# A change to a kernel

A Trainium2 kernel in raw Bass. Each change is traced through the code before it is run; then its result is given, and at the end why.

## The inputs

From the reference program:

~~~python
D_MODEL = 1024
BATCH = 1
SEQ = 512
DEPTH = 1
DEC_BATCH = 8
DEC_SEQ = 1
PAST_LEN = 4096
PAGE_SIZE = 128
A_WIDTH = D_MODEL
A_GROUPS = 8
A_GROUP_DIM = A_WIDTH // A_GROUPS
A_CHUNK = 128
B_DK = 128
B_DV = 128
B_HEADS = D_MODEL // B_DV
B_QK = B_HEADS * B_DK
B_V = B_HEADS * B_DV
C_QKV = 2 * B_QK + B_V
B_CONV = 4
B_CHUNK = 64
N_MEM = 256
M_HEADS = 4
M_HEAD_DIM = D_MODEL // M_HEADS
M_Q = M_HEADS * M_HEAD_DIM
N_GROUPS = 4
EXP_PER_GROUP = 8
N_EXPERTS = N_GROUPS * EXP_PER_GROUP
TOP_K = 2
D_EXPERT = 512
EPS = 1e-6
PROJ_SIZES = (A_WIDTH, A_WIDTH, C_QKV, B_V, B_HEADS, B_HEADS, M_Q, 3 * D_MODEL)
PROJ_WIDTH = 2 * A_WIDTH + C_QKV + B_V + 2 * B_HEADS + M_Q + 3 * D_MODEL
kernel_name = 'hybrid_gmlp_gdn_memxattn_hiermoe_step'
F32 = jnp.float32
~~~

The reference program's inputs, by name, type and shape:

~~~text
x_prompt: float32 [1, 512, 1024]
x_sample: float32 [8, 1, 1024]
mem_prompt: float32 [1, 256, 1024]
cache_mem_k: float32 [1, 8, 256, 4, 256]
cache_mem_v: float32 [1, 8, 256, 4, 256]
state_gdn: float32 [1, 8, 8, 128, 128]
state_conv: float32 [1, 8, 3, 3072]
norm_mix: float32 [1, 1024]
w_in: float32 [1, 1024, 10256]
b_gate: float32 [1, 3072]
w_s: float32 [1, 8, 128, 128]
b_s: float32 [1, 8, 128]
norm_a_v: float32 [1, 1024]
w_conv: float32 [1, 4, 3072]
a_log: float32 [1, 8]
dt_bias: float32 [1, 8]
norm_gdn_out: float32 [1, 128]
norm_mem: float32 [1, 1024]
w_mem_kv: float32 [1, 1024, 2048]
w_o: float32 [1, 1024, 1024]
norm_ffn: float32 [1, 1024]
w_router_group: float32 [1, 1024, 4]
b_router_group: float32 [1, 4]
w_router_expert: float32 [1, 1024, 32]
b_router_expert: float32 [1, 32]
w_exp_gate: float32 [1, 4, 8, 1024, 512]
w_exp_up: float32 [1, 4, 8, 1024, 512]
w_exp_down: float32 [1, 4, 8, 512, 1024]
norm_final: float32 [1024]
~~~

## The kernel

This version passes the check below. Parts that the changes do not touch are left out, as marked.

~~~python
from contextlib import ExitStack
import numpy as np
import concourse.bass as bass
from concourse import mybir
F32 = mybir.dt.float32
F32R = mybir.dt.float32r
BF16 = mybir.dt.bfloat16
I32 = mybir.dt.int32
ALU = mybir.AluOpType
ACT = mybir.ActivationFunctionType
AX = mybir.AxisListType
D = 1024
SEQ = 512
# ... lines 14 to 17 left out
NM = 256
NH = 8
MH = 4
CH = 128
NCH = SEQ // CH
# ... lines 23 to 55 left out
def make_constants():
# ... lines 57 to 65 left out
    def below(s):
        return (p // (2 * s) == f // (2 * s)) & (p // s % 2 == 1) & (f // s % 2 == 0)
    put("merge", below(32))
# ... lines 69 to 81 left out
SLOT = [NH + h for h in range(NH)] + list(range(NH)) + [2 * NH + h for h in range(NH)]
# ... lines 83 to 94 left out
def make_schedule():
    after = {}
    def put(j, *events):
        after.setdefault((j, 1 if j >= QKV_TILE else 0), []).extend(events)
    def gap(g, *events):
        after.setdefault((GB_TILE + g // 4, g % 4), []).extend(events)
# ... lines 101 to 125 left out
    for c in range(NCH):
        put(69 + 2 * c, ("kk", 2 * c), ("kk", 2 * c + 1))
        put(71 + 2 * c, ("a32", c))
    put(73, ("conv_s", 0))
    put(74, ("ln", 1))
    after.setdefault((75, 0), []).extend([("l2_s",), ("sd_prep",)])
    put(76, ("rows", 1))
    after.setdefault((77, 0), []).append(("sd_bcast",))
# ... lines 134 to 143 stand in the diff
    gap(8, ("turn_v", 3))
    gap(9, ("kq", 0), ("kq", 1))
    gap(10, ("s_norm",))
    gap(11, ("mt4", 0))
    gap(13, ("tx4", 0))
    gap(15, ("mt5", 0), ("tk", 0))
    gap(17, ("tx5", 0), ("t_load", 1))
    at = 19
    for c in range(NCH):
        n = c + 1
        steps = [[("ks", c), ("qs", c)], [("ot", c - 1)]] if c else []
        if n < NCH:
            loads = ([("m_load", c + 2)], [("t_load", c + 2)]) if c + 2 < NCH else ([], [])
# ... lines 157 to 160 left out
        for s in steps:
            gap(at, *s)
            at += 1
    gap(46, ("st_zero",))
    gap(57, ("ot", NCH - 1))
    gap(63, ("tile", WO_TILE, 0, 2))
    for h, g in enumerate((62, 62, 63, 63, 63, 63, 63, 63)):
        gap(g, ("fin", h))
    gap(63, ("fin_end",), ("tile", WO_TILE, 1, 2), ("tile", WO_TILE + 1, 0, 1))
# ... lines 170 to 193 left out
CHAIN = ("ks", "qs", "tr", "ss", "au", "mt4", "tx4", "mt5", "tk", "tx5", "ot", "turn_v")
# ... lines 195 to 199 left out
    return (ev[0],) if ev[0] in SESSION else ev
# ... lines 201 to 213 left out
def mm_at(ev, hh=None):
    return MM_FROM[ev] + (1 if ev[0] not in CHAIN or hh == 0 else 2)
def free_at(ev, hh=None):
    return FREE_FROM[ev] + (1 if ev[0] not in CHAIN or hh == 0 else 2)
PAIRS = [_e for _e in SCHEDULE if _e[0] in ("kk", "kq")]
def pair_at(ev):
# ... lines 220 to 226 stand in the diff
    with ctx:
        def sem(name):
            return ctx.enter_context(nc.semaphore(name))
# ... lines 230 to 318 left out
        m_t = [place(f"m_t{i}", [128, NH, 128], "X", 1024 * i) for i in range(2)]
        a32 = place("a32", [128, 32, 32], "X")
        inv = place("inv", [128, 32, 32], "X", 1024)
# ... lines 322 to 328 left out
        inv_t = place("inv_t", [128, 32, 32], "ZG", 3072)
        inv_s = place("inv_s", [128, 256], "MKV", 3072)
# ... lines 331 to 337 left out
        t_up = [place(f"t_up{i}", [128, NH, 128], "CQ", 1024 * i) for i in range(2)]
        t_lo = place("t_lo", [128, NH, 128], "CQ", 2048)
# ... lines 340 to 416 left out
        m_rows = nc.dram_tensor("m_rows", (NCH * NH, 128, 128), F32).ap()
        inv_rows = nc.dram_tensor("inv_rows", (2, 128, 32, 32), F32).ap()
# ... lines 419 to 423 left out
        mem_loaded, ws_loaded = sem("mem_loaded"), sem("ws_loaded")
# ... lines 425 to 450 left out
        rows_split, rows_exp = sem("rows_split"), sem("rows_exp")
        mask_ready = sem("mask_ready")
        e_mm, e_exp, kk_out = sem("e_mm"), sem("e_exp"), sem("kk_out")
# ... lines 454 to 459 stand in the diff
        fin_m, fin_hi, fin_lo = (sem(n) for n in ("fin_m", "fin_hi", "fin_lo"))
        sn_done = sem("sn_done")
        s_q_ready = sem("s_q_ready")
        sd_rhs, sd_u, sd_o, sd_new = (sem(n) for n in ("sd_rhs", "sd_u", "sd_o", "sd_new"))
# ... lines 464 to 490 left out
        slots_added, last_mm, tok_sum = sem("slots_added"), sem("last_rows_mm"), sem("tok_sum")
        tok_scaled, out_turned, fin_done, rank_moved = (sem(n) for n in (
            "tok_scaled", "out_turned", "fin_done", "rank_moved"))
# ... lines 494 to 499 stand in the diff
            eng.wait_ge(psum_free[tile_unit(j)], tiles_on_unit(tile_unit(j), j) + 1)
        def mmed(eng, ev, hh=None):
            eng.wait_ge(side_mm, mm_at(ev, hh))
        def freed(eng, ev, hh=None):
# ... lines 504 to 512 left out
        def _(sp):
# ... lines 514 to 571 left out
            def load_second():
# ... lines 573 to 579 left out
                sp.wait_ge(half_mm, 2)
                for i in range(2):
                    sp.dma_start(e_down[i][:, 0:nf], pair("w_down", 2 + i, 1)[:, 0, 0:nf]).then_inc(ed_loaded[i], 16)
                sp.wait_ge(y_mm, 2)
# ... lines 584 to 597 stand in the diff
            sp.dma_start(consts[:], a["consts"]).then_inc(const_in, 16)
            sp.dma_start(params[:], a["params"]).then_inc(const_in, 16)
            load_block(0)
            load_block(1)
            sp.dma_start(mem[:], a["mem_t"].rearrange("p (k n) -> p k n", k=KD)).then_inc(mem_loaded, 16)
            sp.dma_start(ws_t[:], a["ws_t"].rearrange("p (k n) -> p k n", k=NH)).then_inc(ws_loaded, 16)
            sp.dma_start(bs_row[:], a["bs"].rearrange("p (k n) -> p k n", k=NH).to_broadcast([BIAS_ROWS, NH, CH]))\
                .then_inc(ws_loaded, 16)
            load_block(2)
            for ev in SCHEDULE:
# ... lines 608 to 651 left out
                elif e == "kk":
# ... lines 653 to 655 left out
                    sp.dma_start(m_rows[4 * n:4 * n + 4].rearrange("h j i -> j h i"), stage[:, hs, :])\
                        .then_inc(mt_stored, 16)
                elif e == "a32":
                    c = ev[1]
                    sp.wait_ge(mt_stored, 32 * (c + 1))
                    for b in range(4):
                        sp.dma_start(a32[32 * b + NH * c:32 * b + NH * c + NH],
                                     m_rows[NH * c:NH * c + NH, 32 * b:32 * b + 32, 32 * b:32 * b + 32])\
# ... lines 664 to 667 left out
                elif ev == ("conv_s", 1):
                    sp.wait_ge(ext_ready, 24)
                    sp.dma_start(o["conv_s"].rearrange("p (t j b) -> p t j b", t=24, j=3), ext[:, :, 1:4, :])\
                        .then_inc(out_conv, 16)
                    sp.dma_start(o["conv_p"].rearrange("p (t j) -> p t j", t=24), convp[:]).then_inc(out_conv, 16)
# ... lines 673 to 692 stand in the diff
                        .then_inc(xres_loaded, 16)
                elif ev == ("au", NCH - 1):
                    freed(sp, ("ss", NCH - 1))
# ... lines 696 to 741 left out
        def _(pe):
# ... lines 743 to 762 left out
            def tile(j, part, parts):
# ... lines 764 to 822 left out
                for k in range(KD * part // parts, KD * (part + 1) // parts):
                    if first:
                        pe.wait_ge(h_lo, need - KD + k + 1)
                    for q, (w_, x_) in enumerate(((w1, xh), (w1, xl), (w2, xh))):
                        for dst, ts in moving:
                            last = mm(dst, w_[:, k, cs], x_[:, k, ts],
# ... lines 829 to 844 left out
            def pair_mm(ev):
# ... lines 846 to 851 left out
                mm(decay, ident_b[:], mask_b[:, w:w + 1, :].to_broadcast([128, 4, 128]), start=True, stop=False)
                for u in range(4):
                    at = c * NH + 4 * hh + u
                    last = mm(decay[:, u, :], pick_b[:, at:at + 1].to_broadcast([96, 128]), rows_b[:, w, :],
# ... lines 856 to 883 left out
            def solve_u(c):
                def fn(hh, out):
                    freed(pe, ("ks", c) if c else ("turn_v", 0), hh)
                    freed(pe, ("tx5", c), hh)
                    return four(out, lambda u: t_up[c % 2][:, 4 * hh + u, :], lambda u: v_(c, 4 * hh + u))
                each(("tr", c), fn)
            def state_step(c):
                def fn(hh, out):
                    freed(pe, ("tr", c), hh)
                    freed(pe, ("tk", c), hh)
                    return four(out, lambda u: m_t[c % 2][:, 4 * hh + u, :], lambda u: v_(c, 4 * hh + u))
# ... lines 895 to 901 left out
            def merge_first(n):
                def fn(hh, out):
                    for u in range(4):
                        h = 4 * hh + u
                        last = mm(out[:, u, 0:64].rearrange("p (a n) -> p a n", a=2), m_t[n % 2][:, h, :],
# ... lines 907 to 913 stand in the diff
                up = t_up[n % 2]
                def fn(hh, out):
                    freed(pe, ("mt4", n), hh)
                    for u in range(4):
                        h = 4 * hh + u
                        mm(out[:, u, 0:32], up[:, h, :], x_mid[:, h, 0:32], start=True, stop=True)
                        last = mm(out[:, u, 64:128].rearrange("p (a n) -> p a n", a=2), x_mid[:, h, :],
# ... lines 921 to 926 stand in the diff
                    freed(pe, ("tx4", n), hh)
                    for u in range(4):
                        h = 4 * hh + u
                        last = mm(out[64:128, u, 0:64], m_t[n % 2][0:64, h, 64:128], t_lo[0:64, h, 0:64],
# ... lines 931 to 933 left out
            def merge_second_apply(n):
                def fn(hh, out):
                    freed(pe, ("mt5", n), hh)
                    for u in range(4):
                        h = 4 * hh + u
                        last = mm(out[0:64, u, 0:64], t_lo[64:128, h, 0:64], t_up[n % 2][64:128, h, 64:128],
# ... lines 940 to 944 left out
            def turn_v(c):
                pe.wait_ge(conv_silu, 3 * NH)
                each(("turn_v", c), lambda hh, out: turned(out, lambda u: v_(c, 4 * hh + u)))
# ... lines 948 to 976 left out
            def own(t):
# ... lines 978 to 981 left out
            def experts(n, first_of=None, last_of=None):
# ... lines 983 to 1010 left out
                else:
                    pe.wait_ge(oh_ready, last_of + 1)
                    own(0)
# ... lines 1014 to 1020 left out
                else:
                    own(1)
# ... lines 1023 to 1058 left out
            chain = {"ks": k_on_state, "qs": q_on_state, "tr": solve_u, "ss": state_step, "au": a_on_u, "mt4": merge_first,
                     "tx4": merge_first_apply, "mt5": merge_second, "tx5": merge_second_apply, "tk": turn_k,
                     "turn_v": turn_v, "ot": turn_o}
            pe.wait_ge(const_in, 32)
            for ev in SCHEDULE:
# ... lines 1064 to 1159 left out
                elif e == "p_score":
# ... lines 1161 to 1165 left out
                    for c in range(NCH):
                        dst = side[:, c // 2, (c % 2) * NM:(c % 2 + 1) * NM]
# ... lines 1168 to 1238 left out
                elif e in ("sd_ktok", "sd_utok"):
                    side = begin(ev)
                    if e == "sd_utok":
                        pe.wait_ge(sd_u, 1)
# ... lines 1243 to 1319 left out
                elif e == "final":
# ... lines 1321 to 1339 left out
                    own(2)
# ... lines 1341 to 1343 left out
                    own(3)
# ... lines 1345 to 1347 left out
                    own(4)
# ... lines 1349 to 1353 left out
        def _(act):
# ... lines 1355 to 1365 left out
            def squares(dst, src, done):
                for k in range(KD):
                    fn(dst[:, k, :], src[:, k, :], ACT.Square).then_inc(done, 1)
            def root_mean(ps, n, w):
                dst = rstd[:, 0:w].rearrange("p (a n) -> p a n", a=2)
                link(fn(dst, ps[:, :, 0:w // 2], ACT.Ln, bias=const("eps"), scale=1.0 / n))
# ... lines 1372 to 1374 left out
            def tile(j, part, parts):
# ... lines 1376 to 1385 left out
                if what in ("av", "au"):
                    act.wait_ge(tile_mm, j + 1)
                    dst = av if what == "av" else au
                    fn(whole(dst[:, t, :]), ps, ACT.Gelu_apprx_tanh).then_inc(free, 1)
                elif what in ("ga", "gc"):
                    act.wait_ge(tile_mm, j + 1)
                    fn(ps, ps, ACT.Sigmoid, bias=param("b_gate", t + (16 if what == "gc" else 0)))\
                        .then_inc(tile_act, 1)
                elif what == "gb":
                    act.wait_ge(tile_mm, j + 1)
                    mmed(act, ("sd_state", 1))
                    if t >= 5:
                        act.wait_ge(inv_stored, 32)
                    fn(whole(zg[:, t, :]), ps, ACT.Sigmoid, bias=param("b_gate", t + 8)).then_inc(free, 1)
                elif what == "z":
                    act.wait_ge(tile_mm, j + 1)
                    fn(ps, ps, ACT.Silu).then_inc(tile_act, 1)
                elif what == "qkv":
                    act.wait_ge(tile_mm, j + 1)
                    act.wait_ge(conv_zero, 1)
# ... lines 1406 to 1419 left out
            def decay(ev):
# ... lines 1421 to 1431 left out
                dst = stage if ev[0] == "kk" else a_t
                for u in range(4):
                    h = 4 * hh + u
                    last = fn(dst[:, h, :], bank(ev, 1)[:, u, :], ACT.Exp, bias=col_g[:, c, h:h + 1])
# ... lines 1436 to 1443 left out
            for ev in SCHEDULE:
# ... lines 1445 to 1461 left out
                elif e == "m_sumsq":
                    act.wait_ge(mem_loaded, 16)
# ... lines 1464 to 1535 left out
                elif e == "conv_s":
                    if ev[1]:
                        silu_of(23)
                    own = (slice(0, 2 * NH), slice(2 * NH, 3 * NH))[ev[1]]
                    act.wait_ge(convs_sum, ev[1] + 1)
                    fn(qkv[:, own, SEQ:T], cvs_sum[:, own], ACT.Silu).then_inc(convs_silu, 1)
                    if ev[1] == 0:
                        act.wait_ge(convs_silu, 1)
                        fn(s_sq[:], qkv[:, own, SEQ:T], ACT.Square).then_inc(s_sq_ready, 1)
# ... lines 1545 to 1549 left out
                elif e == "turn_v":
# ... lines 1551 to 1570 left out
                elif e == "mt5":
                    for out, hh, hs in halves(ev):
                        fn(t_lo[64:128, hs, 0:64], out[64:128, :, 0:64], ACT.Copy).then_inc(side_free[UNIT[ev]], 1)
# ... lines 1574 to 1598 left out
                elif e in ("sd_ktok", "sd_utok"):
                    dst = k_st if e == "sd_ktok" else u_st
# ... lines 1601 to 1603 left out
                    def rows_of_st(i):
                        return dst[32 * i:32 * i + NS].rearrange("p h n -> p (h n)").rearrange("p (a n) -> p a n", a=2)
# ... lines 1606 to 1682 left out
        def _(pool):
            tt = nc.gpsimd.tensor_tensor
            def x_lowest(n):
                pool.wait_ge(xp_mid, n + 1)
                tt(part_of(2, n), x_rest[n % 2][:], part_of(1, n), ALU.subtract).then_inc(xp_low, 1)
            pool.wait_ge(const_in, 32)
            for ev in SCHEDULE:
                e = ev[0]
                if e == "tile":
# ... lines 1692 to 1711 left out
                    elif what == "qkv":
# ... lines 1713 to 1717 left out
                        if 1 <= t <= 2 * NH:
# ... lines 1719 to 1721 left out
                            own = qkv[:, SLOT[t - 1], 0:SEQ]
                            tt(l2sq[(t - 1) % 2][:], own, own, ALU.mult).then_inc(l2_sq, 1)
# ... lines 1724 to 1730 left out
                elif e == "a_turn" and ev[1] == 0:
                    pool.wait_ge(ws_loaded, 32)
                    tt(ws_t[:], ws_t[:], const("triu").rearrange("p (o n) -> p o n", o=1)
                       .to_broadcast([128, NH, CH]), ALU.mult).then_inc(ws_masked, 1)
# ... lines 1735 to 1745 left out
                    tt(bs_rest[:], bs_row[:], bs_parts[:], ALU.subtract).then_inc(ws_masked, 1)
# ... lines 1747 to 1751 left out
                    tt(bs_rest[64:65], bs_rest[64:65], bs_parts[64:65], ALU.subtract).then_inc(ws_masked, 1)
                    pool.wait_ge(ws_masked, 10)
                    nc.gpsimd.tensor_copy(bs_parts[64:65], bs_rest[64:65]).then_inc(ws_masked, 1)
                elif e == "ba":
                    pool.wait_ge(small_hi, 1)
                    tt(w_ba_l[:], w_ba[:], w_ba_h[:].bitcast(F32), ALU.subtract).then_inc(small_lo, 1)
                elif e == "zero_inv":
                    pool.wait_ge(kv_used, 2 * NS)
# ... lines 1760 to 1780 stand in the diff
                    mmed(pool, ("l2", 2 * NH - 1))
                    nc.gpsimd.memset(t_up[0][:], 0.0).then_inc(t_zero, 1)
                    nc.gpsimd.memset(t_lo[:], 0.0).then_inc(t_zero, 1)
                    nc.gpsimd.memset(x_mid[:], 0.0).then_inc(zeroed, 1)
                elif e == "t_load" and ev[1]:
# ... lines 1786 to 1788 left out
                    nc.gpsimd.memset(t_up[n % 2][:], 0.0).then_inc(t_zero, 1)
                    mmed(pool, ("tx5", n - 1))
                    nc.gpsimd.memset(t_lo[:], 0.0).then_inc(t_zero, 1)
                elif e == "sq":
                    c = ev[1]
                    pool.wait_ge(o_normed, c + 1)
                    for hh in range(2):
                        o_ = qkv[:, 4 * hh:4 * hh + 4, c * CH:(c + 1) * CH]
                        tt(o_, o_, o_rstd[:, c, 4 * hh:4 * hh + 4].rearrange("p (h o) -> p h o", o=1)
                           .to_broadcast([128, 4, 128]), ALU.mult).then_inc(o_scaled, 1)
# ... lines 1799 to 1809 left out
                elif e == "f_table":
                    freed(pool, ("sd_outer", NH - 1))
                    for i, name in ((3, "tok_hi"), (4, "tok_lo")):
                        nc.gpsimd.tensor_copy(vals[:, :, :, i:i + 1].rearrange("p t e o -> p t (e o)"),
                                              const(name, TT).rearrange("p (t o) -> p t o", o=1).to_broadcast([TT, NT, NE]))\
                            .then_inc(h_consts, 1)
                elif e == "router":
                    pool.wait_ge(rstd_ready, 1)
                    src, at = rstd_t, 0
                    for i in range(3):
# ... lines 1820 to 1822 left out
                        nc.gpsimd.tensor_copy(vals[:, :, :, 6 + i:7 + i].rearrange("p t e o -> p t (e o)"),
                                              rstd_p[:, i, :].rearrange("p (t o) -> p t o", o=1).to_broadcast([TT, NT, NE]))\
                            .then_inc(rstd_parts, 1)
                        at += 1
                        if i < 2:
                            tt(rstd_r[:], src[:], rstd_p[:, i, :], ALU.subtract).then_inc(rstd_parts, 1)
# ... lines 1829 to 1832 left out
                elif e == "w_r_gain":
                    pool.wait_ge(small_loaded, 32)
                    tt(w_r[:], w_r[:], param("norm_ffn").rearrange("p (k o) -> p k o", o=1)
                       .to_broadcast([128, KD, NG + NE]), ALU.mult).then_inc(small_lo, 1)
                elif e == "sd_diag" and ev[1] % 2:
# ... lines 1838 to 1842 left out
                    tt(u_diag[1][:], u_st[:, h:h + 1, :].bitcast(F32).to_broadcast([72, NS, 128]),
                       const("pick3", 72)[:, 0:NS].rearrange("p (b o) -> p b o", o=1).to_broadcast([72, NS, 128]),
# ... lines 1845 to 1889 left out
        def _(dve):
# ... lines 1891 to 1893 left out
            copy = nc.vector.tensor_copy
# ... lines 1895 to 1899 left out
            def weights_lo(b):
                dve.wait_ge(hi_ready, b + 1)
                tt(w_l[b % 3][:], raw[b % 3][:], w_h[b % 2][:].bitcast(F32), ALU.subtract).then_inc(lo_ready, 1)
            def normed(dst, src, gain, n, done):
                for k in range(KD):
                    stt(dst[:, k, :], src[:, k, :], param(gain, k), rstd[:, 0:n], ALU.mult, ALU.mult)\
                        .then_inc(done, 1)
            def normed_split(dst, src, gain, n, done, lo, hi, at):
                for k in range(KD + 1):
                    if k < KD:
                        stt(dst[:, k, :], src[:, k, :], param(gain, k), rstd[:, 0:n], ALU.mult, ALU.mult)\
                            .then_inc(done, 1)
                    if k:
                        dve.wait_ge(h_hi, at + k)
                        tt(lo[:, k - 1, :], dst[:, k - 1, :], hi[:, k - 1, :].bitcast(F32), ALU.subtract)\
                            .then_inc(h_lo, 1)
            def split_lo(lo, hi, src, at):
                for k in range(KD):
                    dve.wait_ge(h_hi, at + k + 1)
                    tt(lo[:, k, :], src[:, k, :], hi[:, k, :].bitcast(F32), ALU.subtract).then_inc(h_lo, 1)
            def tile(j, part, parts):
# ... lines 1921 to 1933 left out
                if what == "mk":
                    copy(mk[:, t, :], pp[u][:, 0, 0:NM]).then_inc(free, 1)
                elif what == "mv":
                    copy(mv[:, t % 2, (t // 2) * BLK:(t // 2 + 1) * BLK], pp[u][:, 0, 0:BLK]).then_inc(free, 1)
# ... lines 1938 to 1940 left out
                elif what == "qm":
# ... lines 1942 to 1944 left out
                    copy(whole(qc[:, t, :]), ps).then_inc(free, 1)
# ... lines 1946 to 1968 left out
            def stack_lo(ev, dst):
# ... lines 1970 to 1973 left out
                tt(lo, pp[UNIT[ev]][0:NS], hi.bitcast(F32), ALU.subtract).then_inc(sd_lo, 1)
# ... lines 1975 to 1978 left out
            def x_remainder(n):
# ... lines 1980 to 1982 left out
                tt(x_rest[n % 2][:], part_bank, part_of(0, n), ALU.subtract).then_inc(xp_rest, 1)
            def late_lo(h):
                dve.wait_ge(fin_hi, h + 1)
                tt(mr_l[:, h, :], mrg[:, h, :], mr_h[:, h, :].bitcast(F32), ALU.subtract).then_inc(fin_lo, 1)
# ... lines 1987 to 1990 left out
            for ev in SCHEDULE:
# ... lines 1992 to 1994 left out
                elif e == "x_sumsq":
# ... lines 1996 to 2006 left out
                    for k in range(KD + 2):
# ... lines 2008 to 2010 left out
                        if k >= 2:
                            dve.wait_ge(h_hi, k - 1)
                            tt(ht_l[:, k - 2, :], x_in[:, k - 2, :], ht_h[:, k - 2, :].bitcast(F32), ALU.subtract)\
# ... lines 2014 to 2020 left out
                elif e == "a_mix":
                    g = ev[1]
                    if g == 0:
# ... lines 2024 to 2026 left out
                        link(tt(s_tmp[:], av[:, :, SEQ:T],
                                param("ws00").rearrange("p (g o) -> p g o", o=1).to_broadcast([128, NH, NS]), ALU.mult))
                        link(tt(s_tmp[:], s_tmp[:],
                                param("bs0").rearrange("p (g o) -> p g o", o=1).to_broadcast([128, NH, NS]), ALU.add))
# ... lines 2031 to 2033 left out
                elif e == "ba_turn":
                    mmed(dve, ev)
                    copy(ba[:, 0:4, :].rearrange("p c n -> p (c n)"), pp[2][:, 0, 0:64])
                    copy(ba[0:NS, 4, :], pp[2][0:NS, 0, 64:80]).then_inc(side_free[2], 1)
                    freed(dve, ev)
                    for rows, ts in ((128, slice(0, 4)), (NS, slice(4, 5))):
                        n = ts.stop - ts.start
                        last = tt(tmp_g[0:rows, 0, ts, :], ba[0:rows, ts, NH:2 * NH],
                                  param("dt_bias")[0:rows].rearrange("p (o h) -> p o h", o=1)
                                  .to_broadcast([rows, n, NH]), ALU.add)
                    last.then_inc(g_step, 1)
                    dve.wait_ge(g_act, 2)
                    for rows, ts in ((128, slice(0, 4)), (NS, slice(4, 5))):
# ... lines 2047 to 2049 left out
                        stt(gate_g[0:rows, ts, :], tmp_g[0:rows, 0, ts, :], -1.0,
                            neg_a[0:rows].rearrange("p (o h) -> p o h", o=1).to_broadcast([rows, n, NH]),
                            ALU.mult, ALU.mult).then_inc(g_step, 1)
                    dve.wait_ge(g_act, 3)
                    stt(ln_beta[:, 0], ba[:, 0:NCH, 0:NH], 0.0, ln_beta[:, 1], ALU.min, ALU.subtract)\
                        .then_inc(g_step, 1)
                elif e == "cumsum":
                    mmed(dve, ev)
                    flat = cum_g[:].rearrange("p c h -> p (c h)")
                    copy(flat, pp[2][:, 0, 0:32]).then_inc(g_step, 1)
                    dve.wait_ge(g_step, 5)
                    tt(beta_g[:], cum_g[:], ln_beta[:, 0], ALU.add)
                    tt(left_g[:].rearrange("p c h -> p (c h)"), pp[2][:, 0, 32:64], flat, ALU.subtract)\
                        .then_inc(g_step, 1)
                elif e == "s_query":
# ... lines 2065 to 2069 left out
                    copy(s_q[:, :, 0:NS * 32:33], qc[:, :, SEQ:T]).then_inc(s_q_ready, 1)
# ... lines 2071 to 2079 left out
                elif e == "s_cols":
                    mmed(dve, ev)
                    copy(s_p[:, :, 0:NS * 32:33], pp[3][:, 0, 0:NM].rearrange("p (g b) -> p g b", b=32)[:, :, 0:NS])\
                        .then_inc(side_free[3], 1)
                elif ev == ("s_value", NS - 1):
                    dve.wait_ge(kv_used, 2 * NS)
                    copy(s_o[:], pp[3][:, 1, 0:NM]).then_inc(side_free[3], 1)
                elif e == "s_back":
                    mmed(dve, ev)
                    copy(qc[:, :, SEQ:T].rearrange("p (h d) b -> p d h b", d=2),
                         pp[3][:, 0, 0:NM].rearrange("p (d h b) -> p d h b", d=2, b=32)[:, :, :, 0:NS])\
                        .then_inc(side_free[3], 1)
                elif e == "p_score":
# ... lines 2093 to 2099 left out
                    tt(prob[:], prob[:], small[:, 3, :].rearrange("p (c o) -> p c o", o=1)
                       .to_broadcast([128, NCH, NM]), ALU.mult).then_inc(soft_norm, 1)
                    nc.vector.memset(small[:, 0, :], 0.0).then_inc(side_free[2], 1)
                elif e == "p_value":
                    mmed(dve, ev)
                    h = ev[1]
                    copy(qc[:, 2 * h:2 * h + 2, 0:SEQ], pp[2][:]).then_inc(side_free[2], 1)
                elif e == "conv_s":
                    own = (slice(0, 2 * NH), slice(2 * NH, 3 * NH))[ev[1]]
                    n = own.stop - own.start
                    dve.wait_ge(ext_ready, (16, 24)[ev[1]])
                    w_ = param("w_conv").rearrange("p (t j o) -> p t j o", t=24, o=1)
                    link(tt(cvs[:, own], ext[:, own], w_[:, own].to_broadcast([128, n, 4, NS]), ALU.mult))
                    nc.vector.tensor_reduce(cvs_sum[:, own], cvs[:, own].rearrange("p t j b -> p t b j"), AX.X, ALU.add)\
                        .then_inc(convs_sum, 1)
                elif e == "l2":
                    mmed(dve, ev)
                    copy(ln_n[:, :, SLOT[ev[1]]], pp[3][:, 0, 0:NCH]).then_inc(side_free[3], 1)
                elif e == "ln":
                    w = ev[1]
                    dve.wait_ge(ln_step, 2 * w + 1)
                    if w == 0:
# ... lines 2122 to 2124 left out
                        link(stt(col_g[:], ln_k, -0.5, cum_g[:], ALU.mult, ALU.subtract))
# ... lines 2126 to 2129 left out
                    link(copy(row_p[:, w, 0, :], full))
                    link(tt(rest, full, row_p[:, w, 0, :], ALU.subtract))
                    link(copy(row_p[:, w, 1, :], rest))
                    tt(row_p[:, w, 2, :], rest, row_p[:, w, 1, :], ALU.subtract).then_inc(rows_split, 1)
                elif e == "rows":
                    mmed(dve, ev)
                    copy(rows_b[:, ev[1], :], pp[2][0:96, 1, 0:128]).then_inc(side_free[2], 1)
                elif e in ("kk", "kq"):
                    n = ev[1]
                    hs = slice(4 * (n % 2), 4 * (n % 2) + 4)
                    dve.wait_ge(e_exp, pair_at(ev))
                    mmed(dve, ev)
                    dst = (stage if e == "kk" else a_t)[:, hs, :]
# ... lines 2143 to 2151 stand in the diff
                    link(tt(qkv[:, 0:2 * NH, SEQ:T], qkv[:, 0:2 * NH, SEQ:T], s_rn[:], ALU.mult))
                    for i in range(2):
                        src = qkv[:, NH - NH * i:2 * NH - NH * i, SEQ:T]
                        copy(s_kq[:, :, :, i], src)
                        for r in range(2):
                            last = copy(s_kq2[:, :, r, :, i], src)
                    last.then_inc(sd_rhs, 1)
                    idb = const("ident", NS)[:, 0:NS].rearrange("p (c o) -> p c o", o=1).to_broadcast([NS, NS, NH])
                    for i, src in enumerate((beta[0:NS, 4, :], s_eg[:])):
                        last = tt(s_rhs[:, i, :, :], idb,
                                  src.rearrange("p (o h) -> p o h", o=1).to_broadcast([NS, NS, NH]), ALU.mult)
                    last.then_inc(sd_rhs, 1)
                    tt(s_qk[:], qkv[:, 0:NH, SEQ:T], qkv[:, NH:2 * NH, SEQ:T], ALU.mult).then_inc(sd_rhs, 1)
                elif e == "sd_bcast":
                    mmed(dve, ev)
                    copy(s_bc[:].rearrange("p a c h -> p (a c h)"), pp[2][:, 0, 0:2 * NS * NH])
                    copy(s_qk[:].rearrange("p h b -> p (h b)"), pp[2][:, 1, 0:NS * NH]).then_inc(side_free[2], 1)
                elif e == "sd_cols":
                    mmed(dve, ev)
                    flat = pp[UNIT[ev]][:].rearrange("p a n -> p (a n)")
                    for hh in range(4):
                        for i in range(2):
                            at = 32 * hh + i
                            last = copy(s_sv[:, 4 * ev[1] + hh, :, i], flat[:, at:at + 130 * (NS - 1) + 1:130])
                    last.then_inc(side_free[UNIT[ev]], 1)
                elif e == "sd_u":
# ... lines 2178 to 2183 left out
                    link(tt(s_u[:], qkv[:, 2 * NH:3 * NH, SEQ:T], s_u[:], ALU.subtract))
                    tt(s_u[:], s_u[:], bb, ALU.mult).then_inc(sd_u, 1)
                    link(tt(s_tmp[:], sv[:, :, :, 1], eg, ALU.mult))
                    dve.wait_ge(sd_u, 1)
# ... lines 2188 to 2195 left out
                elif e == "ks":
# ... lines 2197 to 2199 left out
                    freed(dve, ("turn_v", c))
                    for out, hh, hs in halves(ev):
                        for u in range(4):
                            h = 4 * hh + u
                            v = qkv[:, 2 * NH + h, c * CH:(c + 1) * CH]
                            last = stt(v, out[:, u, :], e_row[:, 0, c, h:h + 1], v, ALU.mult, ALU.subtract)
                        last.then_inc(side_free[UNIT[ev]], 1)
                elif e == "mt4":
# ... lines 2208 to 2210 left out
                    for out, hh, hs in halves(ev):
                        tt(x_mid[:, hs, :].rearrange("p u (a x n) -> p u a x n", a=2, x=2)[:, :, :, 0, :],
                           out[:, :, 0:64].rearrange("p u (a n) -> p u a n", a=2),
                           mask.to_broadcast([128, 4, 2, 32]), ALU.mult).then_inc(side_free[UNIT[ev]], 1)
                elif e == "tx4":
                    for out, hh, hs in halves(ev):
                        tt(t_lo[:, hs, 0:32], t_lo[:, hs, 0:32], out[:, :, 0:32], ALU.subtract)
                        odd = t_up[ev[1] % 2][:, hs, :].rearrange("p u (a x n) -> p u a x n", a=2, x=2)[:, :, :, 1, :]
                        tt(odd, odd, out[:, :, 64:128].rearrange("p u (a n) -> p u a n", a=2),
                           ALU.subtract).then_inc(side_free[UNIT[ev]], 1)
                elif e == "tx5":
                    for out, hh, hs in halves(ev):
                        ts_(t_up[ev[1] % 2][0:64, hs, 64:128], out[0:64, :, 0:64], -1.0, None, ALU.mult)\
                            .then_inc(side_free[UNIT[ev]], 1)
                elif e == "ss":
                    c = ev[1]
                    for out, hh, hs in halves(ev):
                        if c == 0:
                            last = copy(st[:, hs, :], out)
                        for u in range(4 if c else 0):
                            h = 4 * hh + u
                            last = stt(st[:, h, :], st[:, h, :], dec_end[:, c, h:h + 1], out[:, u, :],
                                       ALU.mult, ALU.subtract)
                        last.then_inc(side_free[UNIT[ev]], 1)
                elif e == "au":
                    c = ev[1]
                    for out, hh, hs in halves(ev):
                        o_ = qkv[:, hs, c * CH:(c + 1) * CH]
                        if c == 0:
                            copy(o_, out).then_inc(side_free[UNIT[ev]], 1)
                        else:
                            freed(dve, ("qs", c), hh)
                            tt(o_, o_, out, ALU.subtract).then_inc(side_free[UNIT[ev]], 1)
                elif e == "ot":
                    c = ev[1]
                    cs = slice(c * CH, (c + 1) * CH)
                    for out, hh, hs in halves(ev):
                        copy(qkv[:, hs, cs], out).then_inc(side_free[UNIT[ev]], 1)
# ... lines 2249 to 2261 left out
                elif e == "sd_decay":
                    h = ev[1]
                    own = s1_ring[h % 4]
                    dve.wait_ge(ring_loaded[h % 4], 64 + 16 * (h // 4 + 3))
                    link(tt(own[:], own[:], s_bc[:, 1, :, h:h + 1].to_broadcast([128, NS, 128]), ALU.mult))
                elif e == "sd_outer":
                    h = ev[1]
                    own = s1_ring[h % 4]
                    mmed(dve, ev)
                    flat = own[:].rearrange("p (a b) n -> p a (b n)", a=2)
# ... lines 2272 to 2274 left out
                elif e == "f_prep":
                    k = ev[1]
                    if k == KD - 2:
                        copy(strict_b[:], const("strict", TT)[:, 0:TT])
                        copy(ones_b[:], const("ones", TT))
                elif e == "turn_x" and ev[1] < NPART - 1:
                    x_remainder(ev[1])
                elif e == "router":
                    dve.wait_ge(router_mm, 1)
                    dve.wait_ge(rstd_ready, 1)
                    link(tt(lg[:], pp[3][0:TT, 0, 0:180].rearrange("p (t n) -> p t n", t=NT),
                            rstd_t[:].rearrange("p (t o) -> p t o", o=1).to_broadcast([TT, NT, NG + NE]), ALU.mult))
                    link(tt(lg[:], lg[:], param("b_router")[0:TT].rearrange("p (o n) -> p o n", o=1)
                            .to_broadcast([TT, NT, NG + NE]), ALU.add))
# ... lines 2289 to 2291 left out
                    def wide(x, n):
                        return x.to_broadcast([TT, NT, n])
                    def first_top(one, src, top, tmp, desc, n):
                        d_ = const(desc, TT).rearrange("p (o n) -> p o n", o=1).to_broadcast([TT, NT, n])
# ... lines 2296 to 2301 left out
                    link(tt(prod32[:], lg[:, :, NG:].rearrange("p t (g x) -> p t g x", g=NG),
                            one4.rearrange("p t (g o) -> p t g o", o=1).to_broadcast([TT, NT, NG, EPG]), ALU.mult))
# ... lines 2304 to 2308 left out
                    link(tt(r8[:, :, 0:1, 2], m2, m1, ALU.subtract))
                    tt(r8[:, :, 4:8, 1], gl, wide(g_top, 4), ALU.subtract).then_inc(lg_ready, 1)
                    link(tt(ing[:], oh1[:], oh2[:], ALU.add))
                    o4 = one4.rearrange("p t (g o) -> p t g o", o=1).to_broadcast([TT, NT, NG, EPG])
# ... lines 2313 to 2327 left out
                    def one_hot(ex):
                        at_ = rank[:, :, bass.ds(ex, 2)].rearrange("p t (e o) -> p t e o", o=1)
                        tt(sel[:], slots, at_.to_broadcast([TT, NT, 2, CAP]), ALU.is_equal).then_inc(sel_ready, 1)
# ... lines 2331 to 2348 left out
                elif e == "moe":
                    dve.wait_ge(rounds_set, 1)
                    rounds = dve.value_load(n_rounds[0:1, 0:1], min_val=1, max_val=9)
                    def pair_of(ex):
                        copy(pair_v[:], vals[:, :, bass.ds(ex, 2), :]).then_inc(pair_ready, 1)
# ... lines 2354 to 2411 left out
                elif e == "final":
                    def add_last(t):
                        dve.wait_ge(slots_added, t + 1)
                        dve.wait_ge(last_mm, t + 1)
                        own = yt[:, t, 0, :].rearrange("p (a n) -> p a n", a=2)
                        tt(own, pp[TOK_UNIT[t]][0:TT], own, ALU.add).then_inc(tok_sum, 1)
                    def finish(t):
                        dve.wait_ge(out_turned, t + 1)
                        tt(x1[:, :, t * TT:(t + 1) * TT].rearrange("p (a k) n -> p a k n", a=2),
                           pp[2 + t % 2][:, :, 0:4 * TT].rearrange("p a (k n) -> p a k n", k=4),
                           param("norm_final").rearrange("p (a k o) -> p a k o", a=2, o=1)
                           .to_broadcast([128, 2, KD // 2, TT]), ALU.mult).then_inc(fin_done, 1)
# ... lines 2424 to 2496 left out
~~~

## The check

Each version is built for the chip and then run in the instruction-level simulator with its race detector on. The run must end, and the outputs must be finite and agree with the reference within bounds. A version can fail by a data race, a semaphore race, a deadlock, NaN or inf, wrong values, a read of memory that it has not written, or a refusal by the build. The simulator fills memory that was never written with NaN and refuses most reads of bytes that still belong to an earlier tile.

## Change 1, to the kernel above

~~~diff
--- before.py
+++ after.py
@@ -134,10 +134,10 @@
     put(77, ("sd_state", 0), ("solve", 0, 6))
     put(78, ("sd_cols", 0), ("sd_state", 1), ("solve", 6, 11))
     put(79, ("sd_cols", 1), ("solve", 11, 15))
-    gap(0, ("conv_s", 1), ("solve", 15, 18))
-    gap(1, ("sd_u",), ("solve", 18, 22))
-    gap(2, ("zero",), ("solve", 22, 26), ("turn_v", 0))
-    gap(3, ("solve", 26, 31), ("inv_turn",))
+    gap(0, ("solve", 15, 18), ("conv_s", 1))
+    gap(1, ("zero",), ("solve", 18, 22), ("sd_u",))
+    gap(2, ("solve", 22, 26), ("turn_v", 0))
+    gap(3, ("solve", 26, 31))
     gap(4, ("turn_v", 1))
     gap(5, ("inv_store",))
     gap(6, ("turn_v", 2), ("t_load", 0), ("m_load", 0), ("m_load", 1))
@@ -220,7 +220,7 @@
     return PAIRS.index(ev) + 1
 ROWS_ZEROED = 16 * 11
 EU_EXTRA = 32
-SOLVED = 62
+SOLVED, SOLVE_SPLIT = 62, 15
 TOK_UNIT = (0, 1, 3, 0, 1)
 def build_step(nc, a, o):
     ctx = ExitStack()
@@ -454,6 +454,8 @@
         mt_stored = sem("mt_stored")
         a32_loaded, inv_done, inv_stored = (sem(n) for n in ("a32_loaded", "inv_done", "inv_stored"))
         t_zero, t_loaded = sem("t_zero"), sem("t_loaded")
+        up_loaded, up_from = mem_loaded, 16
+        turn_stored, turn_from = ws_loaded, 32
         m_loaded = [sem(f"m_loaded{i}") for i in range(2)]
         zeroed, st_zeroed = sem("zeroed"), sem("st_zeroed")
         o_normed, o_scaled = sem("o_normed"), sem("o_scaled")
@@ -494,6 +496,15 @@
         dve_chain = sem("dve_chain")
         act_chain = sem("act_chain")
         block = ctx.enter_context(nc.Block())
+        def column_product(tt, j):
+            n, m = 31 - j, j + 1
+            return tt(inv_s[:, 0:n * m].rearrange("p (n m) -> p n m", n=n),
+                      a32[:, j, j + 1:32].rearrange("p (n o) -> p n o", o=1).to_broadcast([128, n, m]),
+                      inv[:, j, 0:m].rearrange("p (o m) -> p o m", o=1).to_broadcast([128, n, m]), ALU.mult)
+        def column_out(tt, j):
+            n, m = 31 - j, j + 1
+            below = inv[:, j + 1:32, 0:m]
+            return tt(below, below, inv_s[:, 0:n * m].rearrange("p (n m) -> p n m", n=n), ALU.subtract)
         def kind(j):
             return BLOCK_KIND[j // 2], j - 2 * FIRST_BLOCK[BLOCK_KIND[j // 2]]
         def out_of_psum(eng, j):
@@ -584,14 +595,20 @@
                 for i in range(2):
                     sp.dma_start(e_down[i][:, nf:2 * nf], pair("w_down", 2 + i, 1)[:, 0, nf:2 * nf]).then_inc(ed_rest, 16)
             def load_inverse(c):
-                sp.wait_ge(t_zero, 2 * c + 1)
-                for i, dst in ((1, t_up[c % 2]), (0, t_lo)):
-                    if i == 0:
+                sp.wait_ge(t_zero, 2 * c + (1 if c else 2))
+                for i, dst in ((1, t_up[c % 2]), (0, t_lo)) if c else ((0, t_lo), (1, t_up[0])):
+                    if c and i == 0:
                         sp.wait_ge(t_zero, 2 * c + 2)
+                    if not c and i == 1:
+                        sp.wait_ge(turn_stored, turn_from + 16)
                     for b in range(4):
                         blk = slice(32 * b, 32 * b + 32)
                         own = slice(32 * b + NH * c, 32 * b + NH * c + NH)
-                        sp.dma_start(dst[blk, :, blk], inv_rows[i, own].rearrange("h i k -> i h k")).then_inc(t_loaded, 16)
+                        sp.dma_start(dst[blk, :, blk], inv_rows[i, own].rearrange("h i k -> i h k"))\
+                            .then_inc(up_loaded if i else t_loaded, 16)
+            def load_chunk_rows(c):
+                sp.dma_start(m_t[c % 2][:], m_rows[NH * c:NH * c + NH].rearrange("h j i -> j h i"))\
+                    .then_inc(m_loaded[c % 2], 16)
             xk = a["x_t"].rearrange("p (k n) -> p k n", k=KD)
             for i in range(2):
                 sp.dma_start(x_in[:, 4 * i:4 * i + 4, :], xk[:, 4 * i:4 * i + 4, :]).then_inc(x_loaded[i], 16)
@@ -673,20 +690,18 @@
                 elif e == "inv_store":
                     sp.wait_ge(inv_done, SOLVED)
                     sp.dma_start(inv_rows[0], inv[:]).then_inc(inv_stored, 16)
+                    load_chunk_rows(0)
                     sp.wait_ge(inv_done, SOLVED + 1)
-                    sp.dma_start(inv_rows[1], inv_t[:]).then_inc(inv_stored, 16)
+                    sp.dma_start(inv_rows[1], inv_t[:]).then_inc(turn_stored, 16)
                 elif e == "t_load":
                     if ev[1] == 0:
-                        sp.wait_ge(inv_stored, 32)
+                        sp.wait_ge(inv_stored, 16)
                     load_inverse(ev[1])
-                elif e == "m_load":
+                elif e == "m_load" and ev[1]:
                     c = ev[1]
                     if c >= 2:
                         mmed(sp, ("ss", c - 2))
-                    elif c == 1:
-                        sp.wait_ge(inv_stored, 32)
-                    sp.dma_start(m_t[c % 2][:], m_rows[NH * c:NH * c + NH].rearrange("h j i -> j h i"))\
-                        .then_inc(m_loaded[c % 2], 16)
+                    load_chunk_rows(c)
                 elif e == "late_loads":
                     mmed(sp, ("tr", NCH - 1))
                     sp.dma_start(x_res[:], a["x_t"].rearrange("p (k n) -> p k n", k=KD))\
@@ -907,7 +922,7 @@
                                   t_lo[:, h, :].rearrange("p (a x n) -> p a x n", a=2, x=2)[:, :, 0, :],
                                   start=True, stop=True)
                     return last
-                pe.wait_ge(t_loaded, 128 * (n + 1))
+                pe.wait_ge(t_loaded, 64 * (n + 1))
                 pe.wait_ge(m_loaded[n % 2], 16 * (n // 2 + 1))
                 each(("mt4", n), fn)
             def merge_first_apply(n):
@@ -921,6 +936,7 @@
                                   up[:, h, :].rearrange("p (a x n) -> p a x n", a=2, x=2)[:, :, 1, :],
                                   start=True, stop=True)
                     return last
+                pe.wait_ge(up_loaded, up_from + 64 * (n + 1))
                 each(("tx4", n), fn)
             def merge_second(n):
                 def fn(hh, out):
@@ -1760,21 +1776,16 @@
                     nc.gpsimd.memset(inv[:], 0.0).then_inc(zeroed, 1)
                     pool.wait_ge(zeroed, 1)
                     nc.gpsimd.memset(inv[:].rearrange("p i k -> p (i k)")[:, 0:1024:33], 1.0).then_inc(zeroed, 1)
-                elif e == "solve":
+                elif e == "solve" and ev[1] < SOLVE_SPLIT:
                     if ev[1] == 0:
                         pool.wait_ge(a32_loaded, 16 * 4 * NCH)
                         pool.wait_ge(zeroed, 2)
                     for j in range(ev[1], ev[2]):
-                        n, m = 31 - j, j + 1
                         if j:
                             pool.wait_ge(inv_done, 2 * j)
-                        step = inv_s[:, 0:n * m].rearrange("p (n m) -> p n m", n=n)
-                        tt(step, a32[:, j, j + 1:32].rearrange("p (n o) -> p n o", o=1).to_broadcast([128, n, m]),
-                           inv[:, j, 0:m].rearrange("p (o m) -> p o m", o=1).to_broadcast([128, n, m]), ALU.mult)\
-                            .then_inc(inv_done, 1)
+                        column_product(tt, j).then_inc(inv_done, 1)
                         pool.wait_ge(inv_done, 2 * j + 1)
-                        below = inv[:, j + 1:32, 0:m]
-                        tt(below, below, step, ALU.subtract).then_inc(inv_done, 1)
+                        column_out(tt, j).then_inc(inv_done, 1)
                 elif e == "zero":
                     pool.wait_ge(conv_silu, 24)
                     pool.wait_ge(convs_silu, 2)
@@ -2143,9 +2154,15 @@
                     tt(dst, bank(ev, 0), dst, ALU.mult).then_inc(kk_out, 1)
                     dve.wait_ge(kk_out, pair_at(ev))
                     nc.vector.memset(small[:, 0, 3:4], 0.0).then_inc(side_free[UNIT[ev]], 1)
-                elif e == "inv_turn":
-                    dve.wait_ge(inv_done, SOLVED)
-                    copy(inv_t[:], inv[:].rearrange("p i k -> p k i")).then_inc(inv_done, 1)
+                elif e == "solve" and ev[1] >= SOLVE_SPLIT:
+                    for j in range(ev[1], ev[2]):
+                        dve.wait_ge(inv_done, 2 * j)
+                        column_product(tt, j).then_inc(inv_done, 1)
+                        dve.wait_ge(inv_done, 2 * j + 1)
+                        column_out(tt, j).then_inc(inv_done, 1)
+                    if ev[2] == 31:
+                        dve.wait_ge(inv_done, SOLVED)
+                        copy(inv_t[:], inv[:].rearrange("p i k -> p k i")).then_inc(inv_done, 1)
                 elif e == "sd_prep":
                     freed(dve, ("l2_s",))
                     dve.wait_ge(g_act, 6)
~~~

### Trace

1. The hunks, in order.
   - Schedule: `solve` now precedes `conv_s 1` in gap 0; `zero` moves to gap 1, `sd_u` goes behind its solve; `inv_turn` disappears.
   - `SOLVE_SPLIT = 15` is added.
   - Aliases: `up_loaded` is `mem_loaded` (base 16), `turn_stored` is `ws_loaded` (base 32).
   - Helpers `column_product` and `column_out` work on `inv_s`, `a32`, `inv`.
   - `load_inverse`: for c = 0 the `t_lo` loads go first, then `t_up[0]` behind `turn_stored`; increments are split between `t_loaded` and `up_loaded`. `load_chunk_rows` is new.
   - SP `inv_store`, `t_load`, `m_load`: the second store counts on `turn_stored`; `m_t[0]` loads earlier; the waits of 32 become 16 or vanish.
   - PE: `mt4` waits for `t_loaded` 64(n+1); `tx4` waits for `up_loaded` 16 + 64(n+1).
   - Pool solves only columns below 15; DVE solves the rest and makes `inv_t`.

2. Does the column hand-over between Pool and DVE hold? Pool runs (0,6), (6,11), (11,15). Column 0 brings `inv_done` to 2, column 7 to 16, column 14 to 30. DVE's first wait at j = 15 is `2 * j` = 30, met only by Pool's last subtraction. Its product makes 31, its wait is 31, its subtraction makes 32. At j = 20 the values are 40, 41, 42; at j = 30 they are 60, 61, 62. The event (26,31) ends with `ev[2] == 31`, waits for 62 = `SOLVED`, and its copy makes 63. Every increment follows a wait on the one before, so the shared semaphore is ordered.

3. Scratch and shapes. At j = 15, n·m = 16·16 = 256, exactly the width of `inv_s`; at j = 30 it is 1·31. Product j+1 waits for 2(j+1), so it cannot overwrite `inv_s` while column j is subtracted. On DVE both inputs are SBUF tensors from partition 0, hence one start quadrant, which is legal. `inv` and `a32` were ready before Pool's column 0 through `zeroed` 2 and `a32_loaded`, and the chain through 30 carries that to DVE.

4. Can the early `zero` clobber live bytes, or block its producers? Pool still waits for `conv_silu` 24, `convs_silu` 2 and `mmed(pool, ("l2", 2 * NH - 1))` before its memsets. `convs_silu` 2 comes from ACT's `conv_s 1` after DVE's `convs_sum`, in gap 0. DVE reaches that after columns 15 to 17, which need only Pool columns already scheduled in tiles 77 to 79. No cycle arises here.

5. Early load of `m_t[0]` at X offset 0, over `a32`. SP issues it after `inv_done` 62, when product 30, the last reader of `a32`, is complete. `inv` sits at X 1024, under `m_t[1]`, so the `inv_t` copy and the first store are untouched by it. The DRAM rows were stored before the `a32` loads, which wait for `mt_stored` 32(c+1).

6. Removed `elif c == 1: sp.wait_ge(inv_stored, 32)`: can the load of `m_t[1]` overwrite `inv` while it is read? On SP, `t_load 0` comes before `m_load 1` in gap 6. It waits for `inv_stored` 16, so the store reading `inv` is complete, and `inv_store` already waited for 63, so the DVE copy is complete. The overwrite is covered.

7. `load_inverse(0)`. It waits for `t_zero` 2, covering both memsets, and issues four `t_lo` loads from `inv_rows[0]`, stored under `inv_stored` 16. It then waits for `turn_stored` 32 + 16 = 48 and issues four `t_up` loads. Counts: `t_loaded` 64, `up_loaded` 16 + 64 = 80. PE's `mt4 0` needs 64 and reads `t_lo`; `tx4 0` needs 80 and reads `t_up`. For c = 1 the totals are 128 and 144. `mt4` as printed does not read `t_up`, so the later wait serves the first reader.

8. Could chunk 1's `t_up` increments satisfy the `up_loaded` 80 wait while chunk 0's are still in flight? `t_load 1` waits for `t_zero` 3, and lines before its Pool memset are left out. That guard cannot be judged from the printed lines. The reused bases are 16 from `mem` and 32 from `ws_t` with `bs_row`; Pool's `pool.wait_ge(ws_loaded, 32)` and ACT's `act.wait_ge(mem_loaded, 16)` stand as the early consumers.

9. Who else waits on `inv_stored`, now that the second store counts elsewhere? Its increments were two stores of 16, total 32. After the change only `sp.dma_start(inv_rows[0], inv[:]).then_inc(inv_stored, 16)` remains, and the other line reads `.then_inc(turn_stored, 16)`. ACT's tile code is outside every hunk and still has, for kind `gb`:
   `if t >= 5: act.wait_ge(inv_stored, 32)`
   That wait protects `inv_t` at ZG 3072 from the sigmoid into `zg[:, t, :]`, and it named the old total.

10. Is the wait reached, and could anything fill it? The gaps are numbered `GB_TILE + g // 4, g % 4`, and `gb` has 1024 / 128 = 8 tiles, so there are gate tiles t = 5 to 7. Tiles t = 0 to 4 skip the wait. At t = 5 ACT needs 32 while `inv_stored` rests at 16 for good. The old waits of 32 in SP matched exactly the two stores, so the passing code's printed count needs no third incrementer. `turn_stored` is `ws_loaded`, a different semaphore, and cannot contribute. ACT's `free` increment for tile 5 sits after the wait, and its later `mt5` and `tile` work is behind it in the same stream. PE's later tiles wait on `psum_free`, and its chain waits on ACT's `side_free`; everything stops.

11. Weighing. The solve split, the scratch width, the early `m_t[0]` load and the reversed load order close on their counts. The open point of step 8 is only possible and depends on unseen lines. The stale ACT wait for 32 on a semaphore that ends at 16 is certain on every schedule. The forecast is a hang at gate tile 5.

Verdict before the run: it deadlocks (chance of passing: 3 in 100).

### Result

The version deadlocked.

~~~text
DeadlockException: Deadlock detected!
simulate(): machine quiescent with 17 timeline(s) still parked — deadlock:
  core 0 I-10972: parked on SemWait { wait: SyncWait { sync_type: semaphore, id: 108, ant_name: Some("w_hi_ready"), wait_mode: sem_ge_imm, wait_value: Some(45), wait_reg: None }, receive_overhead_ns: 7 }
  core 0 I-459: parked on SemWait { wait: SyncWait { sync_type: semaphore, id: 175, ant_name: Some("t_zero"), wait_mode: sem_ge_imm, wait_value: Some(5), wait_reg: None }, receive_overhead_ns: 0 }
  core 0 I-5635: parked on SemWait { wait: SyncWait { sync_type: semaphore, id: 122, ant_name: Some("side_free3"), wait_mode: sem_ge_imm, wait_value: Some(55), wait_reg: None }, receive_overhead_ns: 12 }
  core 0 I-9207: parked on SemWait { wait: SyncWait { sync_type: semaphore, id: 174, ant_name: Some("inv_stored"), wait_mode: sem_ge_imm, wait_value: Some(32), wait_reg: None }, receive_overhead_ns: 8 }
  core 0 I-9990: parked on SemWait { wait: SyncWait { sync_type: semaphore, id: 181, ant_name: Some("o_normed"), wait_mode: sem_ge_imm, wait_value: Some(1), wait_reg: None }, receive_overhead_ns: 35 }
[cut]
~~~

## Trying a fix

Steps 9 and 10 found it: I-9207, parked on `inv_stored` at 32, matches ACT's wait for `gb` tiles from `t >= 5`, and the semaphore rests at 16. The guard must follow the `inv_t` store to `turn_stored`, whose total is 32 + 16 = 48.

~~~diff
--- before.py
+++ after.py
@@ -1412,5 +1412,5 @@
                     mmed(act, ("sd_state", 1))
                     if t >= 5:
-                        act.wait_ge(inv_stored, 32)
+                        act.wait_ge(turn_stored, turn_from + 16)
                     fn(whole(zg[:, t, :]), ps, ACT.Sigmoid, bias=param("b_gate", t + 8)).then_inc(free, 1)
                 elif what == "z":
~~~

The new wait asks for 48, which `ws_t`, `bs_row` and the `inv_t` store supply together, so the sigmoid still cannot overwrite `inv_t` before it is read. The message shows SP waiting for `t_zero` 5, so chunk 1's loads had been issued without a reported race. Left are the open point of step 8, later chunks and unseen waits on the reused semaphores; a pass is likely. Chance of passing: 87 in 100.

The patched version passed the check.

The run confirms in the simulator, not on a chip, that the stale total was the only fault the check could see. The patch cures it: ACT waits for the store that reads `inv_t`, and no part of the change is given up. Dropping ACT's wait for the `inv_rows[0]` store is sound, since that store reads `inv` in X while the sigmoid writes ZG. No other printed wait needs mending.

## Why change 1 failed

The deciding counts are in the code, and the rule is that a wait must not ask for more than all increments of its semaphore can give. Before the change both stores in `inv_store` counted on one semaphore, so the sigmoid stayed off `inv_t` until its store had read it.

A chip would stall too: the Trainium skill's page on debugging hangs lists unsatisfiable semaphore waits as a cause. Not run there.

The trace in hindsight. The forecast was right; steps 9 and 10 decided it and hold.

Step 8 rested on left-out lines about `t_load 1`. The patched version keeps that code and the simulator reported no race there, which settles the doubt for the check only. Step 10's inference that the wait for `t >= 5` is reached is confirmed by the parked instruction.

To carry over. When a change moves one producer's increment to another semaphore, list every wait on the old semaphore across all engines, including code outside the diff, and compare each value with the new total. A wait that guarded the moved producer's work must follow it to the new semaphore, unless another wait covers that work.
